# Hybrid layer step: window attention, spatial gating, gated linear attention, output projection

A Trainium2 kernel in Tile, and a series of changes to it. Each change is traced through the code, then its result is given.

The kernel normalizes 2048 prompt rows and 8 sample rows, projects them with weight slices in three phases (A window attention, B spatial gating, C gated linear attention), stores the mixed rows in `y_d`, and ends with the output projection and a final norm. `prep_slice` loads a slice by DMA into a stage, squares it on ScalarE for a scale, and splits it into high and low fp16 halves in `SL[name]`, so that the projection matmuls take fp16 operands. Projection units run in code order and advance `now` by their matmul columns in `tick`. Side steps are queued with `at` by time and queueing count, and are emitted from `tick` between matmuls. Tile's tracked dependencies and the slots of each tag order the engines.

## The inputs

The reference program's inputs, by name, type and shape:

~~~text
x_prompt: float32 [1, 2048, 1024]
x_sample: float32 [8, 1, 1024]
state_swa_k: float32 [1, 8, 128, 2, 64]
state_swa_v: float32 [1, 8, 128, 2, 64]
state_gla: float32 [1, 8, 4, 64, 128]
rel_bias: float32 [32, 8]
norm_g: float32 [1, 1024]
w_in: float32 [1, 1024, 4368]
sinks: float32 [1, 8]
spatial_w: float32 [1, 8, 128, 128]
spatial_b: float32 [1, 8, 128]
chunk_ln_g: float32 [1, 512]
chunk_ln_b: float32 [1, 512]
gla_w_up: float32 [1, 16, 256]
gla_b_up: float32 [1, 256]
gla_norm_g: float32 [1, 512]
w_out: float32 [1, 1536, 1024]
final_norm_g: float32 [1024]
~~~

## The kernel

This version passes the check below. Parts that the changes do not touch are left out, as marked.

~~~python
import bisect
import math
from contextlib import ExitStack
import concourse.bass as bass
import concourse.tile as tile
from concourse import mybir
from concourse._compat import with_exitstack
from concourse.masks import make_identity
F32 = mybir.dt.float32
F16 = mybir.dt.float16
BF16 = mybir.dt.bfloat16
I32 = mybir.dt.int32
U32 = mybir.dt.uint32
AF = mybir.ActivationFunctionType
ALU = mybir.AluOpType
AX = mybir.AxisListType
PSUM = bass.MemoryType.PSUM
DRAM = bass.MemoryType.DRAM
SEQ = 2048
NB = 8
DM = 1024
DMIX = 1536
EPS = 1e-6
NCH = 8
CT = SEQ // NCH
NTILE = SEQ // 128
QS = 2.0 ** -15
PBIAS = 14.0 * math.log(2.0)
ETAB = 384
OFF = {}
# ... lines 31 to 35 left out
DIN = _o
@with_exitstack
def hybrid_step_kernel(ctx: ExitStack, tc: tile.TileContext, I, O):
    nc = tc.nc
    V, S, G, PE, SP = nc.vector, nc.scalar, nc.gpsimd, nc.tensor, nc.sync
    cst = ctx.enter_context(tc.tile_pool(name="cst", bufs=1))
    sm = ctx.enter_context(tc.tile_pool(name="sm", bufs=4))
    hp_ = ctx.enter_context(tc.tile_pool(name="hT", bufs=8))
    sl_ = ctx.enter_context(tc.tile_pool(name="slot", bufs=4))
    one = ctx.enter_context(tc.tile_pool(name="one", bufs=1))
    wk = ctx.enter_context(tc.tile_pool(name="wk", bufs=2))
    psp = ctx.enter_context(tc.tile_pool(name="psp", bufs=4, space=PSUM))
    psm = ctx.enter_context(tc.tile_pool(name="psm", bufs=4, space=PSUM))
    dr = ctx.enter_context(tc.tile_pool(name="dr", bufs=1, space=DRAM))
    cnt = [0]
    ONE = ("sinkc", "selc", "sw0", "sla", "slx", "sqd", "ski", "spr")
    TWO = ()
    VTB = 7
    FLD = 2.0
    MA0, MAD, MAS, MAP = 17, 6.5, 2.5, 21
    HT0, HTD, HTL = 22, 11, 18
    WB = {"pha": 1, "phb": 1, "yy": 6}
    def nm(s):
        cnt[0] += 1
        return f"{s}_{cnt[0]}"
    def small(shape, dt=F32, tag=None):
        w = 1
        for d in shape[1:]:
            w *= d
        return sm.tile(shape, dt, tag=tag or f"sm{w}", name=nm("sm"), bufs=1 if tag in ONE else 2 if tag in TWO else 8 if w <= 16 else 4)
    def pbank():
        return psp.tile([128, 512], F32, tag="pp", name=nm("pp"))
    def mbank():
        return psm.tile([128, 512], F32, tag="mx", name=nm("mx"))
    def hbuf(shape, dt):
        return hp_.tile(shape, dt, tag="hT", name=nm("hb"))
    def slot(shape, dt):
        return sl_.tile(shape, dt, tag="slot", name=nm("sl"))
    def w4(tag, shape, dt=F32):
        return wk.tile(shape, dt, tag=tag, name=nm(tag), bufs=WB.get(tag, 2))
    y_d = dr.tile([SEQ + NB, DMIX], F32, name="y_d")
    e_d = dr.tile([8, ETAB], F32, name="e_d")
    hs_d = dr.tile([16, DM], F16, name="hs_d")
    ys_d = dr.tile([16, DMIX], F16, name="ys_d")
    sp_d = dr.tile([NB, DIN], F32, name="sp_d")
    w_in = I["w_in"][0]
    w_out = I["w_out"][0]
    xp = I["x_prompt"][0]
    xs = I["x_sample"].rearrange("b t d -> (b t) d")
    ident = cst.tile([128, 128], F32, name="ident")
    ones = cst.tile([128, 128], F32, name="ones")
    upm = cst.tile([128, 128], F32, name="upm")
    gcol = cst.tile([128, 8], F32, name="gcol")
    gmax2 = cst.tile([128, 1], F32, name="gmax2")
    sinkb = cst.tile([128, 8], F32, name="sinkb")
    hs = cst.tile([128, 8, 32], F16, name="hs")
    selg = cst.tile([128, 8], F32, name="selg")
    LR = cst.tile([128, NTILE, 16], F32, name="LR")
    invs = cst.tile([128, 16], F32, name="invs")
    scal = cst.tile([128, 16], F32, name="scal")
    bup = cst.tile([128, 2], F32, name="bup")
    CHB = {1: 10, 2: 3, 4: 4}
    def chain(p, n):
        t = sm.tile([p, 8 * n], F32, tag=f"ch{n}", name=nm("ch"), bufs=CHB[n])
        return [t[:, i * n:(i + 1) * n] for i in range(8)]
    def rsqrt(ch, n):
        v, vh, y, b = ch[0], ch[1], ch[2], ch[3]
        V.tensor_scalar(out=vh, in0=v, scalar1=-0.5, scalar2=None, op0=ALU.mult)
        V.tensor_scalar(out=y.bitcast(I32), in0=v.bitcast(I32), scalar1=1, scalar2=None, op0=ALU.logical_shift_right)
        V.tensor_scalar(out=y.bitcast(I32), in0=y.bitcast(I32), scalar1=-1.0, scalar2=float(0x5F3759DF),
                        op0=ALU.mult, op1=ALU.add)
        for _ in range(3):
            if n == 1:
                V.scalar_tensor_tensor(out=b, in0=y, scalar=vh, in1=y, op0=ALU.mult, op1=ALU.mult)
            else:
                V.tensor_tensor(out=b, in0=y, in1=y, op=ALU.mult)
                V.tensor_tensor(out=b, in0=b, in1=vh, op=ALU.mult)
# ... lines 113 to 122 left out
    SL = {}
    LOADP = {}
    INVI = {}
    def prep_slice(name, idx, cols, stage, dst, nload=1):
# ... lines 127 to 130 left out
        def load_part(a, b):
            if "sg" not in st:
                st["sg"] = stage()
            for ap, k0, k1 in st["sg"]:
                lo, hi = max(a, k0), min(b, k1)
                c = 0
                for off, w in cols:
                    if lo < hi:
                        SP.dma_start(out=ap[:, lo - k0:hi - k0, c:c + w],
                                     in_=w_in[lo * 128:hi * 128, off:off + w].rearrange("(k p) n -> p k n", p=128))
                    c += w
        def load():
            for a in range(0, 8, 2):
                load_part(a, a + 2)
        def sq():
            st["dst"] = dst()
            SL[name] = st["dst"]
            acc = small([128, 4])
            for ap, k0, k1 in st["sg"]:
                for k in range(k0, k1, 2):
                    jk = st["dst"][:, 0, k:k + 2, :].bitcast(BF16)
                    S.activation(out=jk, in_=ap[:, k - k0:k - k0 + 2], func=AF.Square, accum_out=acc[:, k // 2:k // 2 + 1])
            st["acc"] = acc
        def sq2():
            acc = st["acc"]
            ps = mbank()
            PE.matmul(ps[:, 0:4], ones, acc, start=True, stop=True)
            ch = chain(128, 1)
            V.tensor_reduce(out=ch[5], in_=ps[:, 0:4], axis=AX.X, op=ALU.add)
            V.tensor_scalar(out=ch[0], in0=ch[5], scalar1=gmax2, scalar2=2e-20, op0=ALU.mult, op1=ALU.max)
            s = ch[4]
            pow2_scale(ch, 39, s, inv)
            gs = sm.tile([128, 8], F32, tag="gs", name=nm("gs"), bufs=3)
            V.tensor_scalar(out=gs, in0=gcol, scalar1=s, scalar2=None, op0=ALU.mult)
            st["gs"] = gs
        def split(a, b):
            def f():
                for ap, k0, k1 in st["sg"]:
                    for k in range(max(a, k0), min(b, k1)):
                        src = ap[:, k - k0, :]
                        hi = st["dst"][:, 0, k, :]
                        lo = st["dst"][:, 1, k, :]
                        gk = st["gs"][:, k:k + 1]
                        S.activation(out=hi, in_=src, func=AF.Copy, scale=gk)
                        V.scalar_tensor_tensor(out=lo, in0=src, scalar=gk, in1=hi, op0=ALU.mult, op1=ALU.subtract)
            return f
        LOADP[name] = [(lambda a=a: load_part(a, a + 2)) for a in range(0, 8, 2)]
        return [load, sq, sq2, split(0, 4), split(4, 8)]
    def stage_h(n):
        def f():
            return [(hbuf([128, 4, n], F32), 0, 4), (hbuf([128, 4, n], F32), 4, 8)]
        return f
    def stage_slot(n):
        def f():
            return [(slot([128, 8, n], F32), 0, 8)]
# ... lines 186 to 188 left out
    def dst_one(n):
        return lambda: one.tile([128, 2, 8, n], F16, tag="s1", name=nm("s1"))
    hT = {}
    xst = {}
    def h_alloc(c):
        hT[c] = hbuf([128, 2, 8, CT], F16)
# ... lines 195 to 202 left out
    def norm_split(xt, xh, p):
        ch = chain(p, 1)
        S.activation(out=xh[:, 0, :].bitcast(BF16), in_=xt, func=AF.Square, accum_out=ch[4])
        q = 2.0 ** -20
        V.tensor_scalar(out=ch[0], in0=ch[4], scalar1=q / DM, scalar2=q * EPS, op0=ALU.mult, op1=ALU.add)
        rs = rsqrt(ch, 1)
        S.activation(out=xh[:, 0, :], in_=xt, func=AF.Copy, scale=rs)
        V.scalar_tensor_tensor(out=xh[:, 1, :], in0=xt, scalar=rs, in1=xh[:, 0, :], op0=ALU.mult, op1=ALU.subtract)
    def h_tile(t):
# ... lines 212 to 218 left out
    def hs_prep():
        xt, xh = x_bufs(0)
        xt, xh = xt[:NB], xh[:NB]
        SP.dma_start(out=xt, in_=xs)
        norm_split(xt, xh, NB)
        for hl in range(2):
            SP.dma_start(out=hs_d[hl * 8:(hl + 1) * 8, :], in_=xh[:, hl, :])
        h16 = sm.tile([128, 8, 16], F16, tag="h16", name="h16", bufs=1)
        SP.dma_start_transpose(out=h16, in_=hs_d)
        G.memset(hs, 0.0)
        G.tensor_copy(out=hs[:, :, 0:16], in_=h16)
        V.tensor_reduce(out=selg, in_=ident.rearrange("p (g c) -> p c g", c=8), axis=AX.X, op=ALU.add)
    now = [0.0]
    EV = []
    def at(t, *fs):
        for f in fs:
            cnt[0] += 1
            bisect.insort(EV, (t, cnt[0], f))
    def tick(cols):
        now[0] += cols / 2400.0
        while EV and EV[0][0] <= now[0]:
            EV.pop(0)[2]()
    COST = {"unit_va": 24 * 144, "unit_k": 24 * CT, "unit_q": 24 * CT, "unit_qkc": 24 * CT, "unit_f": 36 * 512}
    PASSES = ((0, 0), (0, 1), (1, 0))
# ... lines 243 to 260 left out
                n += 1
            tick(3 * n_)
        return ps
    scolA = cst.tile([128, 4, 8], F32, name="scolA")
    scolC = cst.tile([128, 4, 8], F32, name="scolC")
    slr = cst.tile([16, 8], F32, name="slr")
    def four_way(ps, n, lhs, ws):
        for i, w in enumerate(ws):
            g = 32 * (i % 4)
            PE.matmul(ps[g:g + 32, :n], lhs(i), w, start=(i < 4), stop=(i >= len(ws) - 4))
    def sample_proj(name, n, outs, keep=None):
        w = SL[name]
        inv = INVI[name]
        m = n % 128
        ps = mbank()
        four_way(ps, min(n, 512), lambda i: hs[:, i // 2, :], [w[:, i % 2, i // 2, 0:n] for i in range(16)])
        part = w4("yy", [128, 512])
        S.activation(out=part[:, :n], in_=ps[:, :n], func=AF.Copy, scale=inv)
        if keep is not None or m:
            p2 = mbank()
            cols = range(n // 128) if keep is not None else ()
            for ct in cols:
                PE.matmul(p2[:, ct * 8:ct * 8 + 8], part[:, ct * 128:(ct + 1) * 128], selg, start=True, stop=True)
            if keep is not None:
                V.tensor_copy(out=keep.rearrange("p a b -> p (a b)"), in_=p2[:, 0:32])
            if m:
                PE.matmul(p2[:m, 32:40], part[:, n - m:n], selg, start=True, stop=True)
                V.tensor_copy(out=slr, in_=p2[:m, 32:40])
        if outs:
            p3 = mbank()
            nf = n - m
            PE.matmul(p3[:8, :nf], selg, part[:, :nf], start=True, stop=True)
            row = w4("yy", [8, 512])
            S.copy(row[:, :nf], p3[:8, :nf])
            for a, b, off in outs:
                SP.dma_start(out=sp_d[:, off:off + b - a], in_=row[:, a:b])
    BM = {}
    def startup_consts():
        G.memset(ones, 1.0)
        make_identity(nc, ident)
        SP.dma_start(out=gcol, in_=I["norm_g"][0].rearrange("(k p) -> p k", p=128))
        gm = small([128, 1])
        V.tensor_reduce(out=gm, in_=gcol, axis=AX.X, op=ALU.max, apply_absolute_value=True)
        ps = mbank()
        PE.matmul(ps[:1, 0:128], gm, ident, start=True, stop=True)
        m1 = small([1, 1])
        V.tensor_reduce(out=m1, in_=ps[:1, 0:128], axis=AX.X, op=ALU.max)
        ps2 = mbank()
        PE.matmul(ps2[:, 0:1], ones[0:1, :], m1, start=True, stop=True)
        g1 = small([128, 1])
        V.tensor_copy(out=g1, in_=ps2[:, 0:1])
        V.scalar_tensor_tensor(out=gmax2, in0=g1, scalar=2.0, in1=g1, op0=ALU.mult, op1=ALU.mult)
    lc = {}
    def lc_load():
# ... lines 315 to 317 left out
        relx = sm.tile([33, 8], F32, tag="relx", name="relx", bufs=1)
# ... lines 319 to 325 left out
    def lc_bias():
# ... lines 327 to 331 left out
        BM["t"] = one.tile([128, 8, 256], F32, tag="bm", name="BM")
        for half in range(2):
            lc[half] = w4("Lp", [128, 4, 256])
            SP.dma_start(out=lc[half], in_=bass.AP(tensor=e_d.tensor, offset=half * 4 * ETAB,
                                                   ap=[[1, 128], [ETAB, 4], [1, 256]]))
    def lc_bm(half):
        def f():
            for q in range(2):
                ps = mbank()
                PE.matmul(ps, lc["fl"], lc[half][:, 2 * q:2 * q + 2, :].rearrange("p a b -> p (a b)"),
                          start=True, stop=True)
                V.tensor_scalar(out=BM["t"][:, half * 4 + 2 * q:half * 4 + 2 * q + 2, :].rearrange("p a b -> p (a b)"),
                                in0=ps, scalar1=rS, scalar2=-3e38, op0=ALU.mult, op1=ALU.max)
# ... lines 345 to 356 left out
    def consts_A():
        V.tensor_scalar(out=hgA, in0=INVI["A2"], scalar1=0.5, scalar2=None, op0=ALU.mult)
        V.tensor_scalar(out=cA, in0=hgA, scalar1=INVI["A1"], scalar2=1.0 / QS, op0=ALU.mult, op1=ALU.mult)
    Qt, Kt, Vt, Gt = {}, {}, {}, {}
    def unit_k(c):
        def f():
            ps = mm_col("A1", 0, 128, c)
            kt = w4("kk", [128, 4, 128 + CT], F16)
            Kt[c] = kt
            if c:
                V.tensor_copy(out=kt[:, :, 0:128], in_=Kt[c - 1][:, :, CT:CT + 128])
            for kv in range(2):
                src = ps[kv * 64:kv * 64 + 64, :CT]
                own = slice(kv * 64, kv * 64 + 64)
                oth = slice(64 - kv * 64, 128 - kv * 64)
                hi, lo = kt[:, 2 * kv, 128:], kt[:, 2 * kv + 1, 128:]
                S.activation(out=hi[own], in_=src, func=AF.Copy, scale=QS)
                S.activation(out=hi[oth], in_=src, func=AF.Copy, scale=QS)
                V.scalar_tensor_tensor(out=lo[own], in0=src, scalar=QS, in1=hi[own], op0=ALU.mult, op1=ALU.subtract)
                V.scalar_tensor_tensor(out=lo[oth], in0=src, scalar=QS, in1=hi[own], op0=ALU.mult, op1=ALU.subtract)
            if c == NCH - 1:
                kf = small([128, 128])
                V.tensor_scalar(out=kf, in0=ps[:, CT - 128:CT], scalar1=INVI["A1"], scalar2=None, op0=ALU.mult)
                p2 = mbank()
                PE.transpose(p2[:, 0:128], kf, ident)
                ko = small([128, 128])
                S.copy(ko, p2[:, 0:128])
                SP.dma_start(out=O["swa_k_prompt"][0, 0].rearrange("s k d -> s (k d)"), in_=ko)
        return f
    def unit_va(c, j):
        def f():
            t = 2 * c + j
            ps = mm_tok("A1", 128, 144, c, j)
            vt = sm.tile([128, 2, 2, 64], F16, tag="vt", name=nm("vt"), bufs=VTB)
            Vt[t] = vt
            pv = ps[:, 0:128].rearrange("p (a b) -> p a b", a=2)
            S.activation(out=vt[:, :, 0, :], in_=pv, func=AF.Copy, scale=QS)
            V.scalar_tensor_tensor(out=vt[:, :, 1, :], in0=pv, scalar=QS, in1=vt[:, :, 0, :],
                                   op0=ALU.mult, op1=ALU.subtract)
            V.tensor_scalar(out=LR[:, t, :], in0=ps[:, 128:144], scalar1=INVI["A1"], scalar2=None, op0=ALU.mult)
            if t == NTILE - 1:
                vo = small([128, 128])
                V.tensor_scalar(out=vo, in0=ps[:, 0:128], scalar1=INVI["A1"], scalar2=None, op0=ALU.mult)
                SP.dma_start(out=O["swa_v_prompt"][0, 0].rearrange("s k d -> s (k d)"), in_=vo)
        return f
    def unit_q(c, i):
        def f():
            ps = mm_col("A0", i * 128, 128, c)
            if i == 0:
                Qt[c] = w4("qk", [128, 4, 2, CT], F16)
            qt = Qt[c]
            for par in range(2):
                src = ps[par * 64:par * 64 + 64, :CT]
                own = slice(par * 64, par * 64 + 64)
                oth = slice(64 - par * 64, 128 - par * 64)
                S.activation(out=qt[own, i, par, :], in_=src, func=AF.Copy, scale=QS)
                V.scalar_tensor_tensor(out=qt[oth, i, par, :], in0=src, scalar=QS, in1=qt[own, i, par, :],
                                       op0=ALU.mult, op1=ALU.subtract)
        return f
    def unit_gate(name, hg, c, j):
        def f():
            ps = mm_tok(name, 0, 512, c, j)
            g = w4("yy", [128, 512])
            Gt[2 * c + j] = g
            S.activation(out=g, in_=ps, func=AF.Tanh, scale=hg)
            V.scalar_tensor_tensor(out=g, in0=g, scalar=1.0, in1=ps, op0=ALU.add, op1=ALU.mult)
        return f
    ast = {}
    def a_scores(n, hb):
        def f():
            c, j = divmod(n, 2)
            W = 256 if n else 128
            ko = j * 128 + (256 - W)
            L = w4("Lp", [128, 4, W])
# ... lines 431 to 446 left out
    def a_soft(n, hb):
        def f():
            L = ast[n, hb]["L"]
            sk = sinkb[:, 4 * hb:4 * hb + 4]
            m2 = small([128, 4])
            V.tensor_tensor(out=m2, in0=ast[n, hb]["mx"], in1=sk, op=ALU.max)
            nb = small([128, 4])
            V.tensor_scalar(out=nb, in0=m2, scalar1=-1.0, scalar2=PBIAS, op0=ALU.mult, op1=ALU.add)
            sd = small([128, 4])
            V.tensor_tensor(out=sd, in0=sk, in1=nb, op=ALU.add)
            den = small([128, 4])
            es = small([128, 4])
            S.activation(out=es, in_=sd, func=AF.Exp)
            ast[n, hb]["nb"] = nb
            ast[n, hb]["den"] = den
            ast[n, hb]["es"] = es
        return f
    def a_exp(n, hb, q):
        def f():
            st = ast[n, hb]
            L, nb, den = st["L"], st["nb"], st["den"]
            for i in (2 * q, 2 * q + 1):
                S.activation(out=L[:, i, :], in_=L[:, i, :], func=AF.Exp, bias=nb[:, i:i + 1],
                             accum_out=den[:, i:i + 1])
        return f
    def a_split(n, hb):
        def f():
            st = ast[n, hb]
            L = st["L"]
            W = 256 if n else 128
            P = [w4("pha", [128, 4, W], F16), w4("phb", [128, 4, W], F16)]
# ... lines 478 to 481 left out
            if hb == 0:
                rc = sm.tile([128, 8], F32, tag="rc", name=nm("rc"), bufs=3)
# ... lines 484 to 489 left out
            PT = w4("pt", [128, 2, nt, 128], F16)
# ... lines 491 to 494 left out
    def a_pv(n, hb):
        def f():
# ... lines 497 to 499 left out
            PT = ast[n, hb]["PT"]
# ... lines 501 to 517 left out
        return f
    wsT = {}
    def consts_B():
        t = one.tile([128, 2048], F32, tag="bm", name="phB")
        wsT["w"] = t[:, 0:1024].rearrange("p (a b) -> p a b", a=8)
        wsT["g"] = t[:, 1024:1536]
        wsT["b"] = t[:, 1536:2048]
        wsT["bs"] = sm.tile([128, 8], F32, tag="bs", name="bs", bufs=1)
        ws = [w4("pha", [128, 4, 128]), w4("phb", [128, 4, 128])]
        for q in range(2):
            SP.dma_start(out=ws[q], in_=I["spatial_w"][0, 4 * q:4 * q + 4].rearrange("h i j -> i h j"))
        SP.dma_start(out=wsT["g"], in_=I["chunk_ln_g"].partition_broadcast(128).rearrange("p a b -> p (a b)"))
        SP.dma_start(out=wsT["b"], in_=I["chunk_ln_b"].partition_broadcast(128).rearrange("p a b -> p (a b)"))
        bsr = small([8, 128])
        SP.dma_start(out=bsr, in_=I["spatial_b"][0])
        for q in range(2):
            ps = mbank()
            for i in range(4):
                PE.transpose(ps[:, i * 128:(i + 1) * 128], ws[q][:, i, :], ident)
            V.tensor_tensor(out=wsT["w"][:, 4 * q:4 * q + 4, :], in0=ps.rearrange("p (a b) -> p a b", a=4),
                            in1=upm.unsqueeze(1).to_broadcast([128, 4, 128]), op=ALU.mult)
        ps = mbank()
        PE.transpose(ps[:, 0:8], bsr, ident[:8, :8])
        V.tensor_copy(out=wsT["bs"], in_=ps[:, 0:8])
    vf = {}
    def unit_vb(c, j):
        def f():
            ps = mm_tok("B0", 0, 512, c, j)
            if j == 0:
                vf[c] = w4("kk", [128, 2, 512])
            S.activation(out=vf[c][:, j, :], in_=ps, func=AF.Copy, scale=INVI["B0"])
        return f
    def unit_ub(c, j):
        def f():
            ps = mm_tok("B2", 0, 512, c, j)
            g = Gt[2 * c + j]
            V.tensor_tensor(out=g, in0=ps, in1=g, op=ALU.mult)
        return f
    def ln_stats(src, p, nt):
        mv = small([p, nt, 2])
        for j in range(nt):
# ... lines 559 to 568 left out
        def f():
            r, nmr = ln_stats(vf[c], 128, 2)
            for j in range(2):
                S.activation(out=vf[c][:, j, :], in_=vf[c][:, j, :], func=AF.Identity, scale=r[:, j:j + 1],
                             bias=nmr[:, j:j + 1])
        return f
    def b_aff(c):
        def f():
            for j in range(2):
                V.tensor_tensor(out=vf[c][:, j, :], in0=vf[c][:, j, :], in1=wsT["g"], op=ALU.mult)
                V.tensor_tensor(out=vf[c][:, j, :], in0=vf[c][:, j, :], in1=wsT["b"], op=ALU.add)
# ... lines 580 to 601 left out
    def mixB(c):
        return [[b_ln(c)], [b_aff(c)], [], [b_mix(c, 0)], [b_mix(c, 1)]]
    gl = {}
    bh = {}
    Bm = cst.tile([128, 2, 16], F32, name="Bm")
    Bl = cst.tile([128, 2, 16], F32, name="Bl")
    Fs = cst.tile([128, 2, 16], F32, name="Fs")
    c0 = {}
    wup = []
    def load_wup():
        for hp in range(2):
            t = sm.tile([16, 128], F32, tag="vt", name=nm("wup"), bufs=VTB)
# ... lines 614 to 623 left out
        wst = sm.tile([96, 256], BF16, tag="vt", name="wst", bufs=VTB)
# ... lines 625 to 627 left out
        idb = sm.tile([128, 128], BF16, tag="vt", name="idb", bufs=VTB)
# ... lines 629 to 658 left out
        def f():
            for hp in range(2):
                S.activation(out=c0[g][:, hp, :], in_=bh[g][hp], func=AF.Abs)
            S.activation(out=c0[g], in_=c0[g], func=AF.Exp, scale=-1.0)
        return f
    def c0_ln(gs):
        def f():
            for g in gs:
                S.activation(out=c0[g], in_=c0[g], func=AF.Ln, bias=1.0)
        return f
    def c0_scan(g):
        def f():
            for hp in range(2):
                V.scalar_tensor_tensor(out=c0[g][:, hp, :], in0=bh[g][hp], scalar=0.0, in1=c0[g][:, hp, :],
                                       op0=ALU.min, op1=ALU.subtract)
                for i in range(4):
                    bs_ = slice(i * 128, i * 128 + 128)
                    V.tensor_tensor_scan(out=bh[g][hp][:, bs_], data0=ones, data1=c0[g][:, hp, bs_], initial=0.0,
                                         op0=ALU.mult, op1=ALU.add)
                b3 = bh[g][hp].rearrange("p (n t) -> p n t", t=128)
                V.tensor_copy(out=Bm[:, hp, 4 * g:4 * g + 4], in_=b3[:, :, 63])
                V.tensor_copy(out=Bl[:, hp, 4 * g:4 * g + 4], in_=b3[:, :, 127])
                V.tensor_tensor(out=b3, in0=b3,
                                in1=Bm[:, hp, 4 * g:4 * g + 4].unsqueeze(2).to_broadcast([128, 4, 128]), op=ALU.subtract)
        return f
    def alloc_C():
        s1f = one.tile([128, 2176], F32, tag="s1", name="s1c")
# ... lines 686 to 689 left out
    def consts_C():
        t = one.tile([128, 2048], F32, tag="bm", name="phC")
# ... lines 692 to 701 left out
        def f():
            e = w4("kk", [128, 2, 2, CT])
            Et[c] = e
            g, j = divmod(c, 2)
            for hp in range(2):
                src = bh[g][hp][:, j * CT:(j + 1) * CT]
                S.activation(out=e[:, 0, hp], in_=src, func=AF.Exp, scale=1.0 / 16.0)
                S.activation(out=e[:, 1, hp], in_=src, func=AF.Exp, scale=-1.0 / 16.0)
        return f
    def unit_qkc(c, w, hp):
        def f():
            ps = mm_col("C0", w * 256 + hp * 128, 128, c)
            if w == 0 and hp == 0:
                QKc[c] = w4("qk", [128, 2, 2, CT])
            V.scalar_tensor_tensor(out=QKc[c][:, w, hp, :], in0=ps[:, :CT], scalar=cq if w == 0 else INVI["C0"],
                                   in1=Et[c][:, w, hp, :], op0=ALU.mult, op1=ALU.mult)
        return f
    def unit_vc(c, j):
        def f():
            ps = mm_tok("C1", 0, 512, c, j)
            if j == 0:
                vC[c] = w4("Lp", [128, 2, 512])
            S.activation(out=vC[c][:, j, :], in_=ps, func=AF.Copy, scale=INVI["C1"])
# ... lines 725 to 727 left out
        def f():
            base()
            V.tensor_tensor(out=Gt[2 * c + j], in0=Gt[2 * c + j], in1=gl["gn"], op=ALU.mult)
        return f
    def c_kT(c):
        def f():
            kt = w4("yy", [128, 2, 256])
            gl["kT"] = [kt[:, 0, :], kt[:, 1, :]]
            for j in range(2):
                ps = mbank()
                for hp in range(2):
                    PE.transpose(ps[:, hp * 128:(hp + 1) * 128], QKc[c][:, 1, hp, j * 128:(j + 1) * 128], ident)
                S.copy(gl["kT"][j], ps[:, 0:256])
        return f
    def c_att(c, j):
        def f():
            sl = slice(j * 128, (j + 1) * 128)
            att = gl["att"][j]
            for par in range(2):
                rows = slice(par * 64, par * 64 + 64)
                ps = mbank()
                pv = ps[:, 0:256].rearrange("p (a b) -> p a b", a=2)
                for hp in range(2):
                    PE.matmul(pv[:, hp, :], QKc[c][rows, 1, hp, sl], QKc[c][rows, 0, hp, sl], start=True, stop=True)
                V.copy_predicated(out=att.rearrange("p (a b) c -> p b a c", b=2)[:, par],
                                  mask=upm.bitcast(U32).unsqueeze(1).to_broadcast([128, 2, 128]), data=pv)
# ... lines 754 to 815 left out
    wos = cst.tile([128, 2], F32, name="wos")
    fin = {}
    def wo_sum(i):
        def f():
            st = slot([128, 4, DM], F32)
            SP.dma_start(out=st, in_=w_out[i * 512:(i + 1) * 512, :].rearrange("(k p) n -> p k n", p=128))
            if i == 0:
                fin["acc"] = sm.tile([128, 3], F32, tag="woacc", name="woacc", bufs=1)
            S.activation(out=st, in_=st, func=AF.Square, accum_out=fin["acc"][:, i:i + 1])
            if i == 2:
                ps = mbank()
                PE.matmul(ps[:, 0:3], ones, fin["acc"], start=True, stop=True)
                ch = chain(128, 1)
                V.tensor_reduce(out=ch[4], in_=ps[:, 0:3], axis=AX.X, op=ALU.add)
                V.tensor_scalar(out=ch[0], in0=ch[4], scalar1=2.0, scalar2=2e-30, op0=ALU.mult, op1=ALU.max)
                pow2_scale(ch, 49, wos[:, 0:1], wos[:, 1:2])
        return f
    def wo_load(i):
        def f():
            st = slot([128, 4, DM], F32)
            fin["st", i] = st
            SP.dma_start(out=st, in_=w_out[i * 512:(i + 1) * 512, :].rearrange("(k p) n -> p k n", p=128))
        return f
    def wo_split(i, q):
        def f():
            st = fin["st", i]
            w = hbuf([128, 2, 2, DM], F16)
            wo[2 * i + q] = w
            src = st[:, 2 * q:2 * q + 2, :]
            S.activation(out=w[:, 0], in_=src, func=AF.Copy, scale=wos[:, 0:1])
            V.scalar_tensor_tensor(out=w[:, 1], in0=src, scalar=wos[:, 0:1], in1=w[:, 0], op0=ALU.mult, op1=ALU.subtract)
# ... lines 847 to 850 left out
    FT = {}
    def f_load(t):
        def f():
            F = slot([128, 4096], F32)
            FT[t] = {"y": F[:, 0:1536], "x": F[:, 1536:2560],
                     "h": F[:, 2560:4096].bitcast(F16).rearrange("p (a b) -> p a b", a=2)}
            SP.dma_start(out=FT[t]["y"], in_=y_d[t * 128:(t + 1) * 128, :])
            SP.dma_start(out=FT[t]["x"], in_=xp[t * 128:(t + 1) * 128, :])
# ... lines 859 to 869 left out
    def f_prep(t):
        def f():
            d = FT[t]
            d["inv"] = sm.tile([128, 1], F32, tag="finv", name=nm("finv"), bufs=4)
            y_split(d, 128, d["inv"])
            yT = hbuf([128, 2, 12, 128], F16)
            d["yT"] = yT
            for hl in range(2):
                SP.dma_start_transpose(out=yT[:, hl], in_=d["h"][:, hl, :])
        return f
    def final_norm(xo, out, junk, p):
# ... lines 881 to 885 left out
        SP.dma_start(out=out, in_=junk)
    def unit_f(t, half):
        def f():
            d = FT[t]
# ... lines 890 to 906 left out
            ch = d["ch"]
            S.activation(out=d["y"][:, cs], in_=d["x"][:, cs], func=AF.Square, accum_out=ch[4 + half])
            if half == 1:
                V.tensor_tensor(out=ch[6], in0=ch[4], in1=ch[5], op=ALU.add)
                V.tensor_scalar(out=ch[0], in0=ch[6], scalar1=1.0 / DM, scalar2=EPS, op0=ALU.mult, op1=ALU.add)
# ... lines 912 to 917 left out
        return f
    sa = {}
    def sA_load():
        kp, vp = w4("pt", [128, 8, 128]), w4("pt", [128, 8, 128])
        sa["K"], sa["V"] = kp, vp
        for t, nm_, off in ((kp, "state_swa_k", OFF["ka"]), (vp, "state_swa_v", OFF["va"])):
            SP.dma_start(out=t, in_=I[nm_][0].rearrange("t s k d -> s t (k d)"))
            SP.dma_start(out=t[0:1], in_=sp_d[:, off:off + 128].unsqueeze(0))
        for nm_, o_, off in (("state_swa_k", "swa_k_sample", OFF["ka"]), ("state_swa_v", "swa_v_sample", OFF["va"])):
            src = kp if nm_ == "state_swa_k" else vp
            for a, b in ((16, 128), (1, 16)):
                SP.dma_start(out=O[o_][0, :, a - 1:b - 1].rearrange("t s k d -> s t (k d)"), in_=src[a:b])
            SP.dma_start(out=O[o_][0, :, 127].rearrange("t k d -> t (k d)"), in_=sp_d[:, off:off + 128])
        bs = small([64, 128])
        sa["bias"] = bs
        SP.dma_start(out=bs, in_=bass.AP(tensor=e_d.tensor, offset=127, ap=[[0, 8], [ETAB, 8], [1, 128]]))
        SP.dma_start(out=bs[:, 0:1], in_=bass.AP(tensor=e_d.tensor, offset=255, ap=[[0, 8], [ETAB, 8], [1, 1]]))
        sk = small([64, 1], tag="sinkc")
        sa["sink"] = sk
        SP.dma_start(out=sk, in_=bass.AP(tensor=I["sinks"].tensor, offset=0, ap=[[0, 8], [1, 8], [1, 1]]))
        gg = small([64, 64])
        sa["g"] = gg
        SP.dma_start(out=gg, in_=bass.AP(tensor=sp_d.tensor, offset=OFF["ga"], ap=[[DIN, 8], [64, 8], [1, 64]]))
        sel = small([64, 2], tag="selc")
        sa["sel"] = sel
        SP.dma_start(out=sel, in_=I["c_sel"])
    def sA_kT():
        kt = [w4("pha", [128, 4, 128]), w4("phb", [128, 4, 128])]
        sa["KT"] = kt
# ... lines 947 to 960 left out
    def sA_soft():
# ... lines 962 to 965 left out
        L = small([64, 128])
# ... lines 967 to 979 left out
        P = small([64, 128])
# ... lines 981 to 1028 left out
    def sC_la():
        ea = cst.tile([128, 2, 8], F32, name="sea")
# ... lines 1031 to 1043 left out
    def sC_exp():
# ... lines 1045 to 1047 left out
        ei = cst.tile([128, 2, 8], F32, name="sei")
        S.activation(out=ei, in_=l, func=AF.Exp, scale=-1.0 / 16.0)
        sc["ei"] = ei
    def sC_load():
        sc["S"], sc["v"] = hbuf([128, 8, 2, 128], F32), hbuf([128, 8, 2, 128], F32)
        for e in range(2):
# ... lines 1054 to 1118 left out
    def sF_prep():
        F = slot([128, 4096], F32)
        d = {"y": F[:NB, 0:1536], "x": F[:NB, 1536:2560],
             "h": F[:NB, 2560:4096].bitcast(F16).rearrange("p (a b) -> p a b", a=2)}
        sc["F"] = d
        SP.dma_start(out=d["y"], in_=y_d[SEQ:SEQ + NB, :])
        SP.dma_start(out=d["x"], in_=xs)
        d["inv"] = sm.tile([NB, 1], F32, tag="sfinv", name="sfinv", bufs=1)
        y_split(d, NB, d["inv"])
        for hl in range(2):
            SP.dma_start(out=ys_d[hl * 8:(hl + 1) * 8, :], in_=d["h"][:, hl, :])
        yT = sm.tile([128, 12, 16], F16, tag="ysT", name="ysT", bufs=1)
        SP.dma_start_transpose(out=yT, in_=ys_d)
        d["yT"] = sm.tile([128, 12, 32], F16, tag="ysP", name="ysP", bufs=1)
        G.memset(d["yT"], 0.0)
        G.tensor_copy(out=d["yT"][:, :, 0:16], in_=yT)
    def sF_unit():
        d = sc["F"]
        for half in range(2):
            cs = slice(half * 512, half * 512 + 512)
            ps = mbank()
            four_way(ps, 512, lambda i: d["yT"][:, i // 2, :],
                     [wo[i // 4][:, i % 2, (i // 2) % 2, cs] for i in range(24)])
            part = w4("yy", [128, 512])
            S.copy(part, ps)
            p2 = mbank()
            PE.matmul(p2[:8, :], selg, part, start=True, stop=True)
            V.scalar_tensor_tensor(out=d["x"][:, cs], in0=p2[:8, :], scalar=d["inv"], in1=d["x"][:, cs],
                                   op0=ALU.mult, op1=ALU.add)
        final_norm(d["x"], O["y_sample"].rearrange("b t d -> (b t) d"), d["y"][:, 0:1024], NB)
    def weave(units, side):
        total = sum(COST.get(u.__qualname__.split(".")[2], 24 * 512) for u in units) / 2400.0
        for i, fs in enumerate(side):
            at(now[0] + (i + 1) * total / len(side) - 1e-3, *fs)
        for u in units:
            u()
    def merge(*seqs):
        n = max((len(s) for s in seqs), default=0)
        out = [[] for _ in range(n)]
        for s in seqs:
            for i, fs in enumerate(s):
                out[i * n // len(s)] += fs
        return out
    def spread(steps, at, total):
        out = [[] for _ in range(total)]
        for s, i in zip(steps, at):
            out[min(i, total - 1)].append(s)
        return out
    if True:
# ... lines 1168 to 1205 left out
        TQ, TG, TC = 15.68, 20.48, 25.92
# ... lines 1207 to 1209 left out
        TB = tg[-1]
        for m in range(32):
# ... lines 1212 to 1217 left out
            at(max(t0 + MAP, tg[n] + 0.5 + hb), a_pv(n, hb))
        at(1.0, lambda: h_tile(2))
        at(2.0, lc_bias)
        at(3.0, lambda: h_tile(3))
        at(7.0, lc_bm(0))
        at(9.0, lc_bm(1))
        for t in range(4, NTILE):
            at(HT0 + HTD * (t - 4) - HTL, lambda t=t: x_load(t))
            at(HT0 + HTD * (t - 4), lambda t=t: h_tile(t))
        at(HT0 + HTD * 12, hs_prep)
        at(11.0, prA2[1])
        at(14.0, prA2[2], prA2[3])
        at(18.0, prA2[4], consts_A)
        tb = HT0 + HTD * 12 + 4
        for i, f in enumerate(LOADP["B0"] + prB[0][1:]):
            at(tb + 3 * i, f)
        tb += 24
        for i, f in enumerate(LOADP["B1"]):
            at(tb + 3 * i, f)
        tb = TB - 12
        for i, f in enumerate(prB[1][1:]):
            at(tb + 1.5 * i, f)
        ts = 2 * TQ + TG + 4 * TC + 18
        at(ts, lambda: sample_proj("A1", 272, [(0, 256, OFF["ka"])]))
        at(ts + 8, lambda: sample_proj("A0", 512, [], keep=scolA))
        at(ts + 16, lambda: sample_proj("A2", 512, [(0, 512, OFF["ga"])]))
        at(TB - 3, prB[2][0])
        for u in unitsA(0) + unitsA(1) + gatesA(0) + gatesA(1):
            u()
        for c in range(2, NCH):
            for u in unitsA(c) + gatesA(c):
                u()
        for c in range(NCH):
            units = [unit_vb(c, 0), unit_vb(c, 1), unit_gate("B1", hgB, c, 0), unit_gate("B1", hgB, c, 1),
                     unit_ub(c, 0), unit_ub(c, 1)]
            extra = []
            if c == 0:
                for f in prB[2][1:]:
                    f()
                V.tensor_scalar(out=hgB, in0=INVI["B1"], scalar1=0.5, scalar2=None, op0=ALU.mult)
                V.tensor_scalar(out=cB, in0=hgB, scalar1=INVI["B2"], scalar2=None, op0=ALU.mult)
                side = [[]] * 11 + [[consts_B]]
            else:
                side = mixB(c - 1)
            if c == 1:
                extra = spread([sA_load, sA_kT], [1, 4], 6)
            if c == 2:
                extra = spread([sA_soft, sA_pv,
                                lambda: sample_proj("B0", 512, [(0, 512, OFF["vb"])]),
                                lambda: sample_proj("B1", 512, [(0, 512, OFF["gb"])]),
                                lambda: sample_proj("B2", 512, [(0, 512, OFF["ub"])])], [0, 2, 3, 4, 5], 6)
            if c == 3:
                extra = spread([sB], [2], 6)
            if c == 4:
                extra = spread([load_wup, alloc_C, c0_up(0), c0_up(1), c0_exp(0), c0_exp(1), c0_ln((0, 1)), c0_scan(0), c0_scan(1)],
                               [0, 0, 0, 1, 2, 3, 4, 5, 5], 6)
            if c == 5:
                extra = spread([c0_up(2), c0_up(3), c0_exp(2), c0_exp(3), sC_la, c0_ln((2, 3)), sC_ln, c0_scan(2),
                                c0_scan(3), sC_exp],
                               [0, 1, 2, 2, 3, 4, 4, 5, 5, 5], 6)
            if c == 6:
                extra = spread([prC[0][0]], [3], 6)
            if c == 7:
                extra = spread(prC[0][1:] + [prC[1][0]], [1, 2, 3, 4, 4], 6)
            weave(units, merge(side, extra) or [[]])
        for c in range(NCH):
# ... lines 1284 to 1289 left out
            units = [unit_qkc(c, 0, 0), unit_qkc(c, 0, 1), unit_qkc(c, 1, 0), unit_qkc(c, 1, 1),
                     unit_vc(c, 0), unit_vc(c, 1), unit_gc(c, 0), unit_gc(c, 1)]
            side = []
            extra = []
            if c == 0:
                def hgc():
                    V.tensor_scalar(out=hgC, in0=INVI["C2"], scalar1=0.5, scalar2=None, op0=ALU.mult)
                extra = spread(prC[1][1:] + prC[2][0:3] + [hgc] + prC[2][3:], [0, 0, 0, 1, 1, 3, 3, 3, 4, 4], 8)
            else:
                side = mixC(c - 1)
            if c + 1 < NCH:
                extra = merge(extra, spread([c_exp(c + 1)], [7], 8))
            if c == 1:
                extra = merge(extra, spread([
                    lambda: sample_proj("C0", 512, [], keep=scolC),
                    lambda: sample_proj("C1", 512, [(0, 512, OFF["vc"])]),
                    lambda: sample_proj("C2", 512, [(0, 512, OFF["gc"])])], [1, 4, 6], 8))
            if c == 2:
                extra = merge(extra, spread([sC_load], [0], 8))
            if c == 3:
                extra = merge(extra, spread([sC_mix, sC_state], [0, 2], 8))
            if c in (1, 2, 3):
                extra = merge(extra, spread([wo_sum(c - 1)], [3], 8))
            if c in (4, 5, 6):
                i = c - 4
                extra = merge(extra, spread([wo_load(i), wo_split(i, 0), wo_split(i, 1)], [0, 5, 6], 8))
            if c == 7:
                extra = merge(extra, spread([f_load(0), f_prep(0), f_load(1)], [0, 3, 6], 8))
            weave(units, merge(side, extra) or [[]])
        side = mixC(NCH - 1)
        fin_consts()
        for t in range(NTILE):
            if t + 1 < NTILE and t:
                f_prep(t + 1)()
            if t + 2 < NTILE:
                at(now[0] + FLD, f_load(t + 2))
            ex = []
            if t == 0:
# ... lines 1328 to 1333 left out
_INS = ['x_prompt', 'x_sample', 'state_swa_k', 'state_swa_v', 'state_gla', 'rel_bias', 'norm_g', 'w_in', 'sinks',
        'spatial_w', 'spatial_b', 'chunk_ln_g', 'chunk_ln_b', 'gla_w_up', 'gla_b_up', 'gla_norm_g', 'w_out',
        'final_norm_g']
_OUTS = [('y_prompt', (1, 2048, 1024)), ('y_sample', (8, 1, 1024)), ('swa_k_prompt', (1, 1, 128, 2, 64)),
# ... lines 1338 to 1360 left out
def kernel(**inputs):
    import numpy as np
    import concourse.bacc as bacc
    from concourse.bass_utils import run_bass_kernel_spmd
    nc = bacc.Bacc("TRN2", target_bir_lowering=False, num_devices=1)
    arrays, I, O = {}, {}, {}
    src = {name: np.ascontiguousarray(inputs[name]) for name in _INS}
    src.update(_consts())
    for name, a in src.items():
        arrays[f"in_{name}_dram"] = a
        I[name] = nc.dram_tensor(f"in_{name}_dram", a.shape, mybir.dt.from_np(a.dtype), kind="ExternalInput").ap()
    for i, (name, shape) in enumerate(_OUTS):
        O[name] = nc.dram_tensor(f"out_{i}_dram", shape, F32, kind="ExternalOutput").ap()
    with tile.TileContext(nc) as tc:
        hybrid_step_kernel(tc, I, O)
    r = run_bass_kernel_spmd(nc, [arrays], core_ids=[0])
    return tuple(r.results[0][f"out_{i}_dram"] for i in range(len(_OUTS)))
~~~

## The check

Each version is built for the chip and then run in the instruction-level simulator with its race detector on. The run must end, and the outputs must be finite and agree with the reference within bounds. A version can fail by a data race (a PSUM bank conflict among them), a semaphore race, a deadlock, NaN or inf, wrong values, a read of memory that it has not written, or a refusal by the build. The simulator fills memory that was never written with NaN and refuses most reads of bytes that still belong to an earlier tile. Tile gives a tile its slot at its first write; tiles of one tag take their slots in the order in which the code first writes them, while other ready work may be reordered; a deadlock over slots is found when the kernel is built.

## Change 1, to the kernel above

~~~diff
--- before.py
+++ after.py
@@ -1128,21 +1128,27 @@
         for hl in range(2):
             SP.dma_start(out=ys_d[hl * 8:(hl + 1) * 8, :], in_=d["h"][:, hl, :])
         yT = sm.tile([128, 12, 16], F16, tag="ysT", name="ysT", bufs=1)
+        d["yT"] = yT
         SP.dma_start_transpose(out=yT, in_=ys_d)
-        d["yT"] = sm.tile([128, 12, 32], F16, tag="ysP", name="ysP", bufs=1)
-        G.memset(d["yT"], 0.0)
-        G.tensor_copy(out=d["yT"][:, :, 0:16], in_=yT)
     def sF_unit():
         d = sc["F"]
+        ps = mbank()
+        for ct in range(8):
+            o = ps[:, ct * 16:ct * 16 + 16]
+            for k in range(12):
+                PE.matmul(o, wo[k // 2][:, 0, k % 2, ct * 128:(ct + 1) * 128], d["yT"][:, k, :], start=(k == 0), stop=False)
+            for k in range(12):
+                PE.matmul(o[:, 0:8], wo[k // 2][:, 1, k % 2, ct * 128:(ct + 1) * 128], d["yT"][:, k, 0:8],
+                          start=False, stop=(k == 11))
+        pv = ps[:, 0:128].rearrange("p (a b) -> p a b", b=16)
+        tmp, col = small([128, 8, 8], tag="sfc"), small([128, 8, 8], tag="sfc")
+        S.copy(tmp, pv[:, :, 8:16])
+        V.tensor_tensor(out=col, in0=pv[:, :, 0:8], in1=tmp, op=ALU.add)
         for half in range(2):
+            p2 = mbank()
+            for i in range(4):
+                PE.transpose(p2[:8, i * 128:(i + 1) * 128], col[:, half * 4 + i, :], ident)
             cs = slice(half * 512, half * 512 + 512)
-            ps = mbank()
-            four_way(ps, 512, lambda i: d["yT"][:, i // 2, :],
-                     [wo[i // 4][:, i % 2, (i // 2) % 2, cs] for i in range(24)])
-            part = w4("yy", [128, 512])
-            S.copy(part, ps)
-            p2 = mbank()
-            PE.matmul(p2[:8, :], selg, part, start=True, stop=True)
             V.scalar_tensor_tensor(out=d["x"][:, cs], in0=p2[:8, :], scalar=d["inv"], in1=d["x"][:, cs],
                                    op0=ALU.mult, op1=ALU.add)
         final_norm(d["x"], O["y_sample"].rearrange("b t d -> (b t) d"), d["y"][:, 0:1024], NB)
~~~

The change makes sF_unit compute the sample output as columns, with wo stationary and yT moving, adds the high and low halves, and transposes the result back. Two things are to be checked: whether the eight ct groups sharing bank ps each keep their finished sums when the next group's start clears the written-bits, and whether every wo slice meets the yT columns of its own k.

`ps` is `[128, 512]` F32, one 2 KiB bank. Group `ct` owns columns `ct * 16` to `ct * 16 + 15` and runs 24 matmuls: twelve with high weights over all 16 columns, `start=(k == 0)`, then twelve with low weights over `o[:, 0:8]`, `start=False`. The Trainium skill's PSUM page says that a group's first matmul clears written-bits over the whole bank, and not the data. These are all matmuls of one row tile, which Tile keeps in code order on TensorE's queue and which complete in order, so every matmul of group `ct` comes before those of group `ct + 1`, and nothing accumulates into its columns again. Within a group, k = 0 sets the bits of all 16 columns, so the other 23 add.

`wo_split` fills `wo[2 * i + q]` from `st[:, 2 * q:2 * q + 2, :]`, row blocks 4i + 2q and 4i + 2q + 1 of `w_out`. Block k is thus `wo[k // 2][:, :, k % 2]`, and it meets `d["yT"][:, k, :]`, the pairing that the replaced `i // 2` indices gave. Columns 0:8 hold the high rows and 8:16 the low rows; `col` adds them. The transposes put block `half * 4 + i` at `i * 128` of `p2`, matching `cs`.

Verdict: it passes the check.

Result: the version passed the check.

## Change 2, on top of change 1

~~~diff
--- before.py
+++ after.py
@@ -49,7 +49,7 @@
     dr = ctx.enter_context(tc.tile_pool(name="dr", bufs=1, space=DRAM))
     cnt = [0]
     ONE = ("sinkc", "selc", "sw0", "sla", "slx", "sqd", "ski", "spr")
-    TWO = ()
+    TWO = ("sfc",)
     VTB = 7
     FLD = 2.0
     MA0, MAD, MAS, MAP = 17, 6.5, 2.5, 21
@@ -88,8 +88,7 @@
     gcol = cst.tile([128, 8], F32, name="gcol")
     gmax2 = cst.tile([128, 1], F32, name="gmax2")
     sinkb = cst.tile([128, 8], F32, name="sinkb")
-    hs = cst.tile([128, 8, 32], F16, name="hs")
-    selg = cst.tile([128, 8], F32, name="selg")
+    hs = cst.tile([128, 8, 16], F16, name="hs")
     LR = cst.tile([128, NTILE, 16], F32, name="LR")
     invs = cst.tile([128, 16], F32, name="invs")
     scal = cst.tile([128, 16], F32, name="scal")
@@ -223,11 +222,7 @@
         norm_split(xt, xh, NB)
         for hl in range(2):
             SP.dma_start(out=hs_d[hl * 8:(hl + 1) * 8, :], in_=xh[:, hl, :])
-        h16 = sm.tile([128, 8, 16], F16, tag="h16", name="h16", bufs=1)
-        SP.dma_start_transpose(out=h16, in_=hs_d)
-        G.memset(hs, 0.0)
-        G.tensor_copy(out=hs[:, :, 0:16], in_=h16)
-        V.tensor_reduce(out=selg, in_=ident.rearrange("p (g c) -> p c g", c=8), axis=AX.X, op=ALU.add)
+        SP.dma_start_transpose(out=hs, in_=hs_d)
     now = [0.0]
     EV = []
     def at(t, *fs):
@@ -264,36 +259,37 @@
     scolA = cst.tile([128, 4, 8], F32, name="scolA")
     scolC = cst.tile([128, 4, 8], F32, name="scolC")
     slr = cst.tile([16, 8], F32, name="slr")
-    def four_way(ps, n, lhs, ws):
-        for i, w in enumerate(ws):
-            g = 32 * (i % 4)
-            PE.matmul(ps[g:g + 32, :n], lhs(i), w, start=(i < 4), stop=(i >= len(ws) - 4))
     def sample_proj(name, n, outs, keep=None):
         w = SL[name]
+        nt = (n + 127) // 128
+        ps = mbank()
+        for ct in range(nt):
+            m = min(128, n - ct * 128)
+            o = ps[:m, ct * 16:ct * 16 + 16]
+            for k in range(8):
+                PE.matmul(o, w[:, 0, k, ct * 128:ct * 128 + m], hs[:, k, :], start=(k == 0), stop=False)
+            for k in range(8):
+                PE.matmul(o[:, 0:8], w[:, 1, k, ct * 128:ct * 128 + m], hs[:, k, 0:8], start=False, stop=(k == 7))
+        nf = n // 128
+        col = keep if keep is not None else sm.tile([128, 4, 8], F32, tag="scol", name=nm("scol"), bufs=2)
+        tmp = sm.tile([128, 4, 8], F32, tag="stmp", name=nm("stmp"), bufs=2)
+        pv = ps.rearrange("p (a b) -> p a b", b=16)
         inv = INVI[name]
-        m = n % 128
-        ps = mbank()
-        four_way(ps, min(n, 512), lambda i: hs[:, i // 2, :], [w[:, i % 2, i // 2, 0:n] for i in range(16)])
-        part = w4("yy", [128, 512])
-        S.activation(out=part[:, :n], in_=ps[:, :n], func=AF.Copy, scale=inv)
-        if keep is not None or m:
-            p2 = mbank()
-            cols = range(n // 128) if keep is not None else ()
-            for ct in cols:
-                PE.matmul(p2[:, ct * 8:ct * 8 + 8], part[:, ct * 128:(ct + 1) * 128], selg, start=True, stop=True)
-            if keep is not None:
-                V.tensor_copy(out=keep.rearrange("p a b -> p (a b)"), in_=p2[:, 0:32])
-            if m:
-                PE.matmul(p2[:m, 32:40], part[:, n - m:n], selg, start=True, stop=True)
-                V.tensor_copy(out=slr, in_=p2[:m, 32:40])
-        if outs:
-            p3 = mbank()
-            nf = n - m
-            PE.matmul(p3[:8, :nf], selg, part[:, :nf], start=True, stop=True)
-            row = w4("yy", [8, 512])
-            S.copy(row[:, :nf], p3[:8, :nf])
-            for a, b, off in outs:
-                SP.dma_start(out=sp_d[:, off:off + b - a], in_=row[:, a:b])
+        S.activation(out=tmp[:, :nf, :], in_=pv[:, :nf, 8:16], func=AF.Copy, scale=inv)
+        V.scalar_tensor_tensor(out=col[:, :nf, :], in0=pv[:, :nf, 0:8], scalar=inv, in1=tmp[:, :nf, :],
+                               op0=ALU.mult, op1=ALU.add)
+        if n % 128:
+            m = n % 128
+            S.activation(out=tmp[:m, nf, :], in_=pv[:m, nf, 8:16], func=AF.Copy, scale=inv[:m])
+            V.scalar_tensor_tensor(out=slr, in0=pv[:m, nf, 0:8], scalar=inv[:m], in1=tmp[:m, nf, :],
+                                   op0=ALU.mult, op1=ALU.add)
+        p2 = mbank()
+        for ct in range(nf):
+            PE.transpose(p2[:8, ct * 128:(ct + 1) * 128], col[:, ct, :], ident)
+        row = w4("yy", [8, 512])
+        S.copy(row[:, :nf * 128], p2[:8, :nf * 128])
+        for a, b, off in outs:
+            SP.dma_start(out=sp_d[:, off:off + b - a], in_=row[:, a:b])
     BM = {}
     def startup_consts():
         G.memset(ones, 1.0)
@@ -921,12 +917,11 @@
         kp, vp = w4("pt", [128, 8, 128]), w4("pt", [128, 8, 128])
         sa["K"], sa["V"] = kp, vp
         for t, nm_, off in ((kp, "state_swa_k", OFF["ka"]), (vp, "state_swa_v", OFF["va"])):
-            SP.dma_start(out=t, in_=I[nm_][0].rearrange("t s k d -> s t (k d)"))
+            SP.dma_start(out=t[1:128], in_=I[nm_][0, :, 1:128].rearrange("t s k d -> s t (k d)"))
             SP.dma_start(out=t[0:1], in_=sp_d[:, off:off + 128].unsqueeze(0))
         for nm_, o_, off in (("state_swa_k", "swa_k_sample", OFF["ka"]), ("state_swa_v", "swa_v_sample", OFF["va"])):
-            src = kp if nm_ == "state_swa_k" else vp
-            for a, b in ((16, 128), (1, 16)):
-                SP.dma_start(out=O[o_][0, :, a - 1:b - 1].rearrange("t s k d -> s t (k d)"), in_=src[a:b])
+            SP.dma_start(out=O[o_][0, :, 0:127].rearrange("t s k d -> t (s k d)"),
+                         in_=I[nm_][0, :, 1:128].rearrange("t s k d -> t (s k d)"))
             SP.dma_start(out=O[o_][0, :, 127].rearrange("t k d -> t (k d)"), in_=sp_d[:, off:off + 128])
         bs = small([64, 128])
         sa["bias"] = bs
~~~

The change computes sample_proj as columns with the weights stationary, drops selg and the padding of hs, and makes sA_load copy the shifted state from input to output directly. Two things are to be checked: whether ps holds the complete products for every column tile, including A1's 16-row remainder for slr, and whether K, V and the sample outputs still receive the same rows in sA_load.

Each tile `ct` runs 16 matmuls into columns `ct * 16` to `ct * 16 + 15` of one bank: eight of `w[:, 0, k]` over the 16 columns of `hs`, the first with `start`, then eight of `w[:, 1, k]` over the high rows 0:8. The Trainium skill's PSUM page says that the start flag clears bits and keeps data, and these matmuls, all of one row tile, stay in code order on TensorE's queue and complete in order, so a finished tile's columns survive the next start. For n = 512, nt = nf = 4. For A1, n = 272 gives nt = 3, nf = 2 and m = 16: the third tile fills `ps[:16, 32:48]`, and `pv[:m, nf]` reads exactly that for `slr`. `row` holds 256 columns, all that `outs` asks for.

In `sA_load`, `t[1:128]` receives state rows 1 to 127 and `t[0:1]` the new row of `sp_d`. The old full load had its row 0 overwritten by that same row. The old pairs (16, 128) and (1, 16) sent rows 1 to 127 to output rows 0 to 126. The direct copy of `1:128` to `0:127` sends the same rows, and row 127 still comes from `sp_d`.

Verdict: it passes the check.

Result: the version passed the check.

## Change 3, to the kernel above

~~~diff
--- before.py
+++ after.py
@@ -1229,8 +1229,8 @@
         at(14.0, prA2[2], prA2[3])
         at(18.0, prA2[4], consts_A)
         tb = HT0 + HTD * 12 + 4
-        for i, f in enumerate(LOADP["B0"] + prB[0][1:]):
-            at(tb + 3 * i, f)
+        for f, d in zip(LOADP["B0"] + prB[0][1:], (0, 3, 6, 9, 12, 20, 21.5, 24)):
+            at(tb + d, f)
         tb += 24
         for i, f in enumerate(LOADP["B1"]):
             at(tb + 3 * i, f)
~~~

The change keeps B0's load and square times but delays its sq2 to 20 and its two splits to 21.5 and 24 after tb. Two things are to be checked: whether both splits have written SL["B0"] before unit_vb(0, 0) reads it, and whether B1's first load_part, scheduled at the same time as B0's last split, can get its slot in the order in which the two are emitted.

`tb` is 22 + 11 * 12 + 4 = 158, so the splits are queued at 179.5 and 182. A phase-A chunk costs TQ = 15.68 for its projections and 2 * 5.12 for its gates, which makes TC = 25.92; the phase lasts 2 * TQ + TG + 6 * TC = 207.36. `tick` emits every event whose time has passed. `unit_vb(0, 0)` is called only after the phase-A loops, so both splits, and the `sq2` at 178 that gives them `gs`, stand before its matmuls in code.

B1's first `load_part` is queued at `tb + 24`, also 182. `at` sorts by `(t, cnt[0], f)`; B0's loop runs first and its split has the smaller count, so it is popped first. B0's stage is read by the squares at 170 and by the two splits, all emitted ahead of B1's load, so the release of that stage depends on nothing after the load. B0's `dst` is still first written by `sq` at 170, so the stages and results ask for slots in the same order as in the kernel above.

Verdict: it passes the check.

Result: the version passed the check.
